# A change to a kernel

A Trainium2 kernel in Tile. Each change is traced through the code before it is run; then its result is given, and at the end why.

## The inputs

From the reference program:

~~~python
D_MODEL = 1024
BATCH = 1
SEQ = 256
DEPTH = 2
N_MIXERS = 2
EPS = 1e-6
LRU_WIDTH = 1280
LRU_BLOCKS = 10
LRU_BLOCK_W = LRU_WIDTH // LRU_BLOCKS
LRU_CONV = 4
LRU_C = 8.0
N_HEADS = 16
HEAD_DIM = 64
N_KV = 4
GROUP = N_HEADS // N_KV
N_BRANCH = 3
CMP_BLOCK = 32
CMP_STRIDE = 16
CMP_HIDDEN = 256
SEL_BLOCK = 64
N_SELECT = 8
WINDOW = 512
Q_BLOCK = 64
FORCED_BONUS = 1e4
NEG = -1e30
Q_COLS = N_HEADS * HEAD_DIM
KV_COLS = 2 * N_KV * HEAD_DIM
NSA_IN = Q_COLS + N_BRANCH * KV_COLS + N_BRANCH * N_HEADS
D_FF = 3072
FFN_CONV = 3
GRID_W = 64
CTX_LEN = 256
CONV_W = 512
CONV_K = 31
NA_HEADS = 8
NA_W = NA_HEADS * HEAD_DIM
NA_KH_MAX = 8
NA_KW = 16
NA_QCW = 16
NA_KCW = 32
NA_NCB = GRID_W // NA_QCW
GQA_Q_HEADS = 8
GQA_KV_HEADS = 2
GQA_Q_W = GQA_Q_HEADS * HEAD_DIM
GQA_KV_W = GQA_KV_HEADS * HEAD_DIM
Q_BLOCK_2 = 128
FFN_HIDDEN = ((8 * D_MODEL + 767) // 768) * 256
ROPE_THETA = 10000.0
NEG_2 = -1e30
IN_WIDTH = sum(IN_SPLITS)
_drawn_inputs = setup_inputs
def setup_inputs(seed=0):
    out = dict(first_inputs(seed))
    for name, value in second_inputs(seed + 1).items():
        if name != "x":
            out[name + "_2"] = value
    return out
def setup_inputs(seed=0):
    import zlib
    import numpy as np
    out = dict(_drawn_inputs(seed))
    spreads = {}
    factors = {'lru_gate_b': 3.116,
     'nsa_cmp_b1': 8.0,
     'ffn_conv_b': 3.666,
     'b_mod_2': 4.288,
     'norm1_g_2': 6.2,
     'norm2_g_2': 2.696,
     'conv_b_2': 8.0,
     'conv_ln_g_2': 6.082,
     'conv_ln_b_2': 8.0,
     'na_rpb_2': 8.0,
     'q_norm_g_2': 8.0,
     'k_norm_g_2': 8.0}
    for name, (base, spread) in spreads.items():
        noise = np.random.default_rng([zlib.crc32(name.encode()), seed]).standard_normal(out[name].shape)
        drawn = base * np.exp(spread * noise) if base else spread * noise
        out[name] = __import__('jax').numpy.asarray(drawn.astype(out[name].dtype))
    for name, factor in factors.items():
        out[name] = (out[name] * factor).astype(out[name].dtype)
    return out
~~~

## The kernel

This version passes the check below. Parts that the changes do not touch are left out, as marked.

~~~python
import numpy as np
import concourse.bass as bass
import concourse.tile as tile
from concourse import mybir
F32 = mybir.dt.float32
F32R = mybir.dt.float32r
AF = mybir.ActivationFunctionType
ALU = mybir.AluOpType
PSUM = bass.MemoryType.PSUM
EPS = 1e-6
NEG = -1e30
T = 256
NH = 16
SLOPES = [2.0 ** (-8.0 * (i + 1) / NH) for i in range(NH)]
VEC = {}
_n = 0
for _name, _c in (
    ("lru_g", 8), ("lru_cw", 40), ("lru_cb", 10), ("lru_gb", 20), ("lru_a", 10),
    ("nsa_g", 8), ("cmp_pos", 32), ("ffn_g", 16), ("ffn_cw", 144), ("ffn_cb", 48),
    ("fin_g", 8), ("b_mod", 96), ("n1_g", 16), ("n2_g", 16), ("cw", 248), ("cb", 8),
    ("ln_g", 8), ("ln_b", 8), ("qn", 2), ("kn", 2), ("fin2_g", 8),
):
    VEC[_name] = (_n, _c)
    _n += _c
NV = _n
CST = {}
# ... lines 27 to 31 left out
NC_ = _n
def head_order():
    return [((2 * p + hf) * 4 + r) for p in range(2) for r in range(4) for hf in range(2)]
def constants():
    c = np.zeros((128, NC_), np.float32)
    def put(name, a):
        o, n = CST[name]
        c[:, o:o + n] = np.asarray(a, np.float32).reshape(128, n)
# ... lines 40 to 49 left out
    put("slp", np.tile(np.array([SLOPES[h] for h in head_order()], np.float32), (128, 1)))
# ... lines 51 to 65 left out
    tt = np.arange(256)
# ... lines 67 to 81 left out
def out_pieces(w, groups):
    out, k = [], 0
    for n in groups:
        out.append(w[128 * k:128 * (k + n)].reshape(n, 128, n, 1024 // n).transpose(2, 1, 0, 3).reshape(n, 128, 1024))
        k += n
    return np.concatenate(out)
def mtiles(w, tiles):
    cols = np.concatenate(tiles)
    return w[:, cols].reshape(8, 128, len(tiles), 128).transpose(2, 1, 0, 3).reshape(len(tiles), 128, 1024)
def tcols(start, n):
    return [np.arange(start + 128 * i, start + 128 * i + 128) for i in range(n)]
def wide(w, cols):
    return w[:, cols].reshape(8, 128, len(cols)).transpose(1, 0, 2).reshape(128, -1)
# ... lines 95 to 98 left out
    def xt(x):
        return np.ascontiguousarray(x.reshape(T, 8, 128).transpose(2, 1, 0))
# ... lines 101 to 104 left out
    def put(name, a):
        o, n = VEC[name]
        vec[:, o:o + n] = np.asarray(a).reshape(n, 128).T
# ... lines 108 to 138 left out
    def kvc(br, kv):
        return 1024 + br * 512 + kv * 256
# ... lines 141 to 171 left out
        tiles = tcols(gk_, 1)
# ... lines 173 to 192 left out
def build(tc, A, out, stop=99):
# ... lines 194 to 196 left out
    copy = nc.scalar.copy
    mm = nc.tensor.matmul
    tt = nc.vector.tensor_tensor
    stt = nc.vector.scalar_tensor_tensor
    ts = nc.vector.tensor_scalar
    AX = mybir.AxisListType.X
    def pool(name, bufs=1, side="left", **kw):
        return tc.tile_pool(name=name, bufs=bufs, side=side, reuse_waits="tile", **kw)
    with ExitStack() as es:
        cp = es.enter_context(pool("cp"))
        wp = es.enter_context(pool("wp"))
        sp = es.enter_context(pool("sp"))
        x = cp.tile([128, 8, T], F32, name="x")
        vec = cp.tile([128, NV], F32, name="vec")
        cst = cp.tile([128, NC_], F32, name="cst")
# ... lines 212 to 214 left out
        def late_loads():
            nc.sync.dma_start(cst, A["cst"])
            nc.sync.dma_start(vec[:, VEC["nsa_g"][0]:NV], A["vec"][:, VEC["nsa_g"][0]:NV])
        def V(name, i, n=1):
            o = VEC[name][0] + i
            return vec[:, o:o + n]
        def C(name, a=0, b=None):
            o, n = CST[name]
            return cst[:, o + a:o + (n if b is None else b)]
        ident = C("ident")
        one2 = C("ones")
        epst = cp.tile([128, 1], F32, name="epst")
        nc.vector.memset(epst, EPS)
        mods = [[cp.tile([128, 48], F32, name=f"mod{l}{s}") for s in range(2)] for l in range(2)]
        extra, wturn = [], [0]
        def wtile(ap, w=1024):
            raw = wp.tile([128, 1024], F32, name="raw", tag="raw", bufs=3)
            nc.sync.dma_start(raw[:, :w], ap)
            i = wturn[0] % (3 + len(extra))
            wturn[0] += 1
            pl = wp if i < 3 else extra[i - 3]
            nb = 3 if i < 3 else extra.count(pl)
            h = pl.tile([128, 1024], F32R, name="wh", tag="wh", bufs=nb)
            l = pl.tile([128, 1024], F32R, name="wl", tag="wl", bufs=nb)
            copy(h[:, :w], raw[:, :w])
            tt(l[:, :w], raw[:, :w], h[:, :w].bitcast(F32), op=ALU.subtract)
            return h[:, :w], l[:, :w]
        def mview(ch, k):
            return [c.rearrange("p (k c) -> p k c", k=k) for c in ch]
        def mtile(ap):
            return mview(wtile(ap), 8)
        def mm3(ps, w, xx, start, stop):
            mm(ps, w[0], xx[0], start=start, stop=False, skip_group_check=True)
            mm(ps, w[0], xx[1], start=False, stop=False, skip_group_check=True)
            return mm(ps, w[1], xx[0], start=False, stop=stop, skip_group_check=True)
        def mm3_halves(pss, ws, xs, first=True):
            for j, (a, b) in enumerate(((0, 0), (0, 1), (1, 0))):
                for hf in range(2):
                    r = slice(hf * 64, hf * 64 + 64)
                    inst = mm(pss[hf], ws[a][r], xs[b][r], start=first and j == 0, stop=j == 2, skip_group_check=True)
            return inst
        def proj(ps, ch, xs, n=slice(0, T), first=True):
            for k in range(8):
                last = mm3(ps, [c[:, k] for c in ch], [a[:, k, n] for a in xs], first and k == 0, k == 7)
            return last
        def bc(ap, n):
            return ap.unsqueeze(1).to_broadcast([ap.shape[0], n, ap.shape[1]])
        def v2(ps):
            return ps.rearrange("p (a t) -> p a t", a=2)
        def rsqrt_small(pl, src, n, scale, nm):
            r = pl.tile([128, n], F32, name=nm, bufs=2)
            v = pl.tile([128, n], F32, name=nm + "v", bufs=2)
            t = pl.tile([128, n], F32, name=nm + "t", bufs=2)
            act(r, src, AF.Sqrt, scale=scale, bias=epst)
            ts(v, src, scale, EPS, op0=ALU.mult, op1=ALU.add)
            nc.vector.reciprocal(r, r)
            tt(t, r, r, op=ALU.mult)
            tt(t, t, v, op=ALU.mult)
            ts(t, t, -0.5, 1.5, op0=ALU.mult, op1=ALU.add)
            tt(r, r, t, op=ALU.mult)
            return r
        def col_sums(ps, o, src, first, last, ncols=T):
            for t in range(ncols // 128):
                mm(ps[:, o + 2 * t:o + 2 * t + 2], src[:, 128 * t:128 * t + 128], one2, start=first and t == 0,
                   stop=last, skip_group_check=True)
        def spread(ps, r, c0, ntok, first=True):
            for t in range(ntok):
                last = mm(ps[:, 128 * t:128 * t + 128], r[:, c0 + 2 * t:c0 + 2 * t + 1].to_broadcast([128, 128]), ident,
                          start=first and t == 0, stop=True, skip_group_check=True)
            return last
        def behind(inst):
            return ExitStack() if inst is None else tc.issue_after(inst.ins)
# ... lines 287 to 290 left out
        def mm_ps(nm="mm"):
            return pmm.tile([128, 512], F32, name=nm, tag="mm", bufs=3)
        def ac_ps(nm="ac"):
            return pmm.tile([128, 512], F32, name=nm, tag="ac", bufs=4)
        xgh = p1.tile([128, 8, T], F32R, name="xgh")
        xgl = p1.tile([128, 8, T], F32R, name="xgl")
        xs = (xgh, xgl)
        class Norm:
            def __init__(self, gname, gi):
                self.g, self.gi = gname, gi
                self.ps = mm_ps("nps")
            def pair(self, i):
# ... lines 303 to 306 left out
                if i == 0:
                    self.acc = p1.tile([128, 2, T], F32, name="sqa2")
                    act(self.acc, x[:, 0:2], AF.Square)
                    return
                sq = sp.tile([128, 2, T], F32, name="sq", bufs=2)
# ... lines 312 to 316 left out
            def finish(self, inst):
                with tc.issue_after(inst.ins):
                    for k in range(2):
                        col_sums(self.ps, 0, self.acc[:, k], k == 0, False)
                        col_sums(self.ps, 0, self.sq[:, k], False, k == 1)
                self.tok = rsqrt_small(sp, self.ps[:, 0:4], 4, 1.0 / 1024, "rt")
                spread(self.ps[:, 256:512], self.tok, 0, 2)
                self.rstd = sp.tile([128, T], F32, name="rstd", bufs=2)
                copy(self.rstd, self.ps[:, 256:512])
        def out_mm(acc, w, y, m, first, last):
            return mm3(acc[m // 2][:, (m % 2) * T:(m % 2) * T + T], [c[:, m * 128:m * 128 + 128] for c in w], y,
                first and m % 2 == 0, last)
        def out_proj(acc, ws, ys, first, last, on_pair=None):
            if not last:
                for w, y, f in zip(ws, ys, (first, False)):
# ... lines 332 to 341 left out
        def out_acc():
            return [ac_ps(f"oacc{i}") for i in range(4)]
        def finish(t=None):
            nc.sync.dma_start(out, x if t is None else t)
        def fold_gains(l, s):
            mv = mods[l][s]
            stt(mv[:, 8:16], mv[:, 8:16], 1.0, V("n1_g", 8 * l, 8), op0=ALU.add, op1=ALU.mult)
            if (l, s) != (1, 1):
                stt(mv[:, 32:40], mv[:, 32:40], 1.0, V("n2_g", 8 * l, 8), op0=ALU.add, op1=ALU.mult)
        def modulation():
            ct = p1.tile([128, 8, 2], F32, name="ct")
            nc.sync.dma_start(ct, A["cT"])
            cs = p1.tile([128, 8, 32], F32, name="cs")
            nc.gpsimd.memset(cs, 0.0)
            th = p1.tile([128, 8, 2], F32, name="cth")
# ... lines 357 to 359 left out
            def steps(l):
                for g in range(3):
                    ps = pmm.tile([128, 512], F32, name="gm", tag="gm", bufs=1)
                    for k in range(8):
                        w = p1.tile([128, 2048], F32, name="gw_", bufs=2)
# ... lines 365 to 369 left out
                    gs = p1.tile([128, 512], F32, name="gs", bufs=1)
                    copy(gs, ps)
                    pt = pmm.tile([128, 512], F32, name="gm", tag="gm", bufs=1)
# ... lines 373 to 381 left out
        GEMV = (6, 0, 0, 8, 8)
        with pool("lru") as lp:
# ... lines 384 to 388 left out
            hgb = lp.tile([128, 20], F32, name="hgb")
            ts(hgb, V("lru_gb", 0, 20), 0.5, None, op0=ALU.mult)
            z1 = lp.tile([128, 10], F32, name="z1")
            z2 = lp.tile([128, 10], F32, name="z2")
            z3 = lp.tile([128, 10], F32, name="z3")
            sp4 = lp.tile([128, 10], F32, name="sp4")
# ... lines 395 to 410 left out
            for i in range(2):
                xp = lp.tile([128, 2, 260], F32, name=f"xp{i}")
                nc.vector.memset(xp[:, :, 0:4], 0.0)
                xps.append(xp)
            xc = lp.tile([128, 10, T], F32, name="xc")
            tr = lp.tile([128, 10, T], F32, name="tr")
            ti = lp.tile([128, 10, T], F32, name="ti")
            aa = lp.tile([128, 10, T], F32, name="aa")
            yb = lp.tile([128, 10, T], F32, name="yb")
            def split2(src):
                h = lp.tile([128, 2, T], F32R, name="s2h", bufs=2)
                l = lp.tile([128, 2, T], F32R, name="s2l", bufs=2)
                copy(h, src)
                tt(l, src, h.bitcast(F32), op=ALU.subtract)
                return h, l
            def gate_w(i):
                n = 1024 if i < 2 else 512
                raw = wp.tile([128, 1024], F32, name="raw", tag="raw", bufs=3)
                nc.sync.dma_start(raw[:, :n], A["lru_gw"][:, 1024 * i:1024 * i + n])
                h = lp.tile([128, 1024], F32R, name="gwh", bufs=2)
                l = lp.tile([128, 1024], F32R, name="gwl", bufs=2)
                copy(h[:, :n], raw[:, :n])
                tt(l[:, :n], raw[:, :n], h[:, :n].bitcast(F32), op=ALU.subtract)
                return [c.rearrange("p (n g d) -> p n g d", n=4, g=2) for c in (h, l)]
# ... lines 435 to 496 left out
        def modulate(n):
            for _ in range(n):
                next(gemv, None)
        with tc.high_priority(offset=-100000):
# ... lines 501 to 503 left out
        def conv_ffn(l, nm, next_norm, middle=iter(())):
            with pool(f"ffn{l}") as fp:
                apads = []
                for i in range(2):
                    ap = fp.tile([128, 2, 258], F32, name=f"apad{i}")
# ... lines 509 to 512 left out
                for j in range(13):
                    cur = None
                    if j < 12:
# ... lines 516 to 526 left out
                        cv = fp.tile([128, 2, T], F32, name="cv", bufs=2)
# ... lines 528 to 537 left out
                        fh = fp.tile([128, 2, T], F32R, name="fh", bufs=2)
                        fl = fp.tile([128, 2, T], F32R, name="fl", bufs=2)
# ... lines 540 to 552 left out
        nm = conv_ffn(0, nm, lambda: Norm("nsa_g", 0))
# ... lines 554 to 556 left out
        with pool("nsa") as np_, ExitStack() as ph:
            px = ph.enter_context(pool("nsx"))
            hrtok = np_.tile([128, 4], F32, name="hrtok")
            w2 = np_.tile([128, 256], F32, name="w2")
            b1t = np_.tile([1, 512], F32, name="b1t")
            on64 = np_.tile([1, 64], F32, name="on64")
# ... lines 563 to 565 left out
            kzh = np_.tile([128, 2, 2, T], F32R, name="kzh")
            kzl = np_.tile([128, 2, 2, T], F32R, name="kzl")
            kcz = np_.tile([128, 2, 32], F32, name="kcz")
            nc.gpsimd.memset(kcz, 0.0)
            blk = px.tile([128, 2, 16, 64], F32, name="blk")
            nc.gpsimd.memset(blk, 0.0)
            hz = px.tile([128, 2, 2, 4, 32], F32, name="hz")
            nc.gpsimd.memset(hz, 0.0)
            def in_pair(t0):
                ps = mm_ps()
                for i in range(2):
                    last = proj(ps[:, i * T:i * T + T], mtile(A["nsa_in"][t0 + i]), xs, first=i == 0)
                    if t0 + i == 0:
                        nm.finish(last)
                        ts(hrtok, nm.tok, 0.5, None, op0=ALU.mult)
                return ps
            for kv in range(2):
                ps = in_pair(2 * kv)
                st = px.tile([128, 2, T], F32, name="st", bufs=2)
                tt(st, v2(ps), bc(nm.rstd, 2), op=ALU.mult)
                bk = px.tile([128, 2, 2, T], F32, name=f"bk{kv}")
# ... lines 587 to 597 left out
            def compress_part(q):
                w1 = []
                for kv in range(2):
                    raw = px.tile([128, 1024], F32, name="w1r", bufs=3)
                    nc.sync.dma_start(raw, A["cmp_w1"][kv, q])
                    w1.append(raw.rearrange("p (j c) -> p j c", j=4))
                for j in range(4):
                    for kv in range(2):
                        mm(ph_ps[kv * 64:kv * 64 + 64, 0:T], blk[:, kv, 4 * q + j], w1[kv][:, j],
                           start=q == 0 and j == 0, stop=False, skip_group_check=True)
            def keys(br):
                ps = in_pair(4 + 2 * br)
                kf = px.tile([128, 2, T], F32, name="kf")
                tt(kf, v2(ps), bc(nm.rstd, 2), op=ALU.mult)
                copy(kzh[:, :, br], kf)
                tt(kzl[:, :, br], kf, kzh[:, :, br].bitcast(F32), op=ALU.subtract)
            vs = np_.tile([128, 2, 2, T], F32, name="vs")
            gts = np_.tile([128, 2, 48], F32, name="gts")
# ... lines 616 to 629 left out
            qf = np_.tile([128, 8, T], F32, name="qf")
            qh = np_.tile([128, 8, T], F32R, name="qh")
            ql = np_.tile([128, 8, T], F32R, name="ql")
            def queries(j):
                query_parts(j, in_pair(8 + 2 * j))
            def query_parts(j, ps):
                for i in range(2):
                    m = 2 * j + i
                    stt(qf[:, m], ps[:, i * T:i * T + T], C("qsc", m, m + 1), nm.rstd, op0=ALU.mult, op1=ALU.mult)
                s = slice(2 * j, 2 * j + 2)
                copy(qh[:, s], qf[:, s])
                tt(ql[:, s], qf[:, s], qh[:, s].bitcast(F32), op=ALU.subtract)
            keys(0)
            compress_part(0)
# ... lines 644 to 652 left out
            hid = px.tile([128, T], F32, name="hid")
# ... lines 654 to 657 left out
            ht = px.tile([128, 2, 64], F32, name="ht")
# ... lines 659 to 672 left out
            vc = np_.tile([128, 2, 64], F32, name="vc")
            pvc = ac_ps("pvc")
            for p in range(2):
                for i in range(2):
                    mm(pvc[:, p * 64:p * 64 + 64], hz[:, i, p].rearrange("p a b -> p (a b)"),
                       w2[:, 128 + i * 64:192 + i * 64], start=i == 0, stop=i == 1)
            copy(vc, pvc[:, 0:128].rearrange("p (a b) -> p a b", a=2))
            values(0)
            values(1)
# ... lines 682 to 684 left out
            pcz = pa_.tile([128, 2, 2, 8, 32], F32, name="pcz")
            nc.gpsimd.memset(pcz, 0.0)
            pct = pa_.tile([128, 4, T], F32, name="pct")
            def cmp_attention(p):
                hs = slice(8 * p, 8 * p + 8)
                for q in range(2):
# ... lines 691 to 694 left out
                    sc = pa_.tile([128, 8, 16], F32, name="sc", bufs=2)
# ... lines 696 to 698 left out
                    mx = pa_.tile([128, 8], F32, name="cmx", bufs=2)
                    nc.vector.tensor_reduce(mx, sc, axis=AX, op=ALU.max)
                    tt(sc, sc, mx.unsqueeze(2).to_broadcast([128, 8, 16]), op=ALU.subtract)
                    act(sc, sc, AF.Exp)
                    nc.vector.tensor_reduce(mx, sc, axis=AX, op=ALU.add)
# ... lines 704 to 707 left out
            def cmp_transpose(p):
                for q in range(2):
                    ptc = ac_ps("ptc")
                    for i in range(2):
                        nc.tensor.transpose(ptc[:, 128 * i:128 * i + 128],
                                            pcz[:, q, p, 4 * i:4 * i + 4].rearrange("p a b -> p (a b)"), ident)
                    copy(pct[:, 2 * p:2 * p + 2, q * 128:q * 128 + 128], ptc[:, 0:256].rearrange("p (a b) -> p a b", a=2))
            dist = C("dist")
            qs = (qh, ql)
            def scores(i):
                p = i // 4
                p0 = pa_.tile([128, 2, 2, 128], F32, name="p0", bufs=3)
                p1_ = pa_.tile([128, 2, 2, T], F32, name="p1", bufs=3)
                mx = pa_.tile([128, 2, 2, 2], F32, name="mx", bufs=3)
                ls = pa_.tile([128, 2, 2, 2], F32, name="ls", bufs=3)
# ... lines 723 to 750 left out
            def flip(p0, p1_):
                pta = pa_.tile([128, 2, 2, T], F32, name="pta", bufs=2)
                ptb = pa_.tile([128, 2, 2, 128], F32, name="ptb", bufs=2)
                tb = ac_ps("tb")
                for hf in range(2):
                    ta = ac_ps("ta")
                    for br in range(2):
                        nc.tensor.transpose(ta[:, br * T:br * T + 128], p0[:, hf, br], ident)
                        nc.tensor.transpose(ta[:, br * T + 128:br * T + T], p1_[:, hf, br, 0:128], ident)
                        nc.tensor.transpose(tb[:, hf * 256 + br * 128:hf * 256 + br * 128 + 128],
                                            p1_[:, hf, br, 128:256], ident)
                    copy(pta[:, hf], v2(ta))
                copy(ptb, tb.rearrange("p (a b t) -> p a b t", a=2, b=2))
                return pta, ptb
            def outputs(i, pta, ptb):
# ... lines 766 to 774 left out
                for hf in range(2):
                    r0 = 32 * (2 * (i % 2) + hf)
                    mm(po[hf * 64:hf * 64 + 64, 0:T], vc[r0:r0 + 32, p], pct[r0:r0 + 32, i // 2],
                       start=False, stop=True, skip_group_check=True)
                copy(qh[:, i], po[:, 0:T])
                tt(ql[:, i], po[:, 0:T], qh[:, i].bitcast(F32), op=ALU.subtract)
            def others():
                for j in (2, 3):
                    ps = pmm.tile([128, 512], F32, name="gm", tag="gm", bufs=1)
# ... lines 784 to 792 left out
                for m in range(4):
                    po = pmm.tile([128, 512], F32, name="gm", tag="gm", bufs=1)
# ... lines 795 to 829 left out
        hh = bb.tile([128, 8, 512], F32R, name="hh")
        hl = bb.tile([128, 8, 512], F32R, name="hl")
        hs = (hh, hl)
        def norm_mod(src, r, l, s, which, gain=None):
            sh, sc = (0, 8) if which == 1 else (24, 32)
            n = slice(s * T, s * T + T)
            mv = mods[l][s]
            gain = mv[:, sc:sc + 8] if gain is None else gain
            for k in range(8):
                t = sp.tile([128, T], F32, name="nt", bufs=2)
                stt(t, src[:, k], gain[:, k:k + 1], r, op0=ALU.mult, op1=ALU.mult)
                act(hh[:, k, n], t, AF.Identity, bias=mv[:, sh + k:sh + k + 1])
                stt(hl[:, k, n], t, mv[:, sh + k:sh + k + 1], hh[:, k, n].bitcast(F32), op0=ALU.add, op1=ALU.subtract)
        class Stats:
            def __init__(self, src):
                self.src = src
                self.acc = sp.tile([128, T], F32, name="sqa", bufs=2)
            def tile(self, k):
                if k == 0:
                    act(self.acc, self.src[:, 0], AF.Square)
                    return
                sq = sp.tile([128, 2, T], F32, name="sq", bufs=2)[:, 0]
                act(sq, self.src[:, k], AF.Square)
                (nc.gpsimd if k < 7 else nc.vector).tensor_tensor(self.acc, self.acc, sq, op=ALU.add)
                if k == 1:
                    act(sp.tile([128, 1], F32, name="pre"), self.src[:, 0, 0:1], AF.Sqrt, scale=0.0, bias=epst)
            def finish(self, inst):
                self.sums(inst)
                return self.spread_out(None)
            def sums(self, inst, alloc=None):
                self.ps = (alloc or ac_ps)("sps")
                with behind(inst):
                    col_sums(self.ps, 0, self.acc, True, True)
                self.r = rsqrt_small(sp, self.ps[:, 0:4], 4, 1.0 / 1024, "rt")
            def spread_out(self, inst):
                with behind(inst):
                    self.spread = spread(self.ps[:, 256:512], self.r, 0, 2)
                return self.ps[:, 256:512]
        class FinalNorm:
            def __init__(self):
                self.ps = mm_ps("fps")
            def pair(self, i):
                for k in (2 * i, 2 * i + 1):
                    g = V("fin_g", k)
                    if k == 0:
                        self.acc = p1.tile([128, 2, T], F32, name="sqa2")
                    sq = sp.tile([128, 2, T], F32, name="sq", bufs=2) if k else self.acc
                    s1, s2 = sq[:, 0], sq[:, 1]
                    act(s1, x[:, k], AF.Square)
                    act(s2, x[:, k], AF.Square, scale=g)
                    if k:
                        tt(self.acc, self.acc, sq, op=ALU.add)
            def finish(self, inst):
# ... lines 883 to 886 left out
                ms = sp.tile([128, 4], F32, name="ms2")
# ... lines 888 to 894 left out
                self.gm = sp.tile([128, 8], F32, name="gm8")
                tt(self.gm, mods[0][0][:, 8:16], V("fin_g", 0, 8), op=ALU.mult)
            def apply(self):
                for k in range(8):
                    stt(x[:, k], x[:, k], V("fin_g", k), self.pb[:, 0:T], op0=ALU.mult, op1=ALU.mult)
        def context():
            with pool("cx0", side="right") as c0:
                cx = c0.tile([128, 8, T], F32, name="cx0")
                nc.sync.dma_start(cx, A["ctxT"])
                yield
                st = Stats(cx)
                for k in range(8):
                    st.tile(k)
                    yield
                st.sums(None, gm_ps)
                for _ in gemv:
                    pass
                yield
                norm_mod(cx, st.spread_out(None), 0, 1, 1)
                yield
        def gm_ps(nm):
            return pmm.tile([128, 512], F32, name=nm, tag="gm", bufs=1)
# ... lines 917 to 921 left out
        def mm_ps(nm="mm"):
            turn[0] += 1
            if turn[0] % 4 == 0:
                return pmm.tile([128, 512], F32, name=nm, tag="gm", bufs=1)
            return pmm.tile([128, 512], F32, name=nm, tag="mm", bufs=3)
        def begin(inst):
            fin.finish(inst)
            norm_mod(x, fin.pb[:, T:512], 0, 0, 1, fin.gm)
            return fin.spread
        if stop == 4:
            return finish()
        def out_group(aps, ys, l, gate, streams, N, after=None):
            nk = len(ys)
            pm_ = 8 // nk
            if after is None:
                for i, a in enumerate(aps):
                    w = mview(wtile(a), nk)
                    for j in range(pm_):
                        m = i * pm_ + j
                        ps = ac_ps("og")
                        for k in range(nk):
                            mm3(ps[:, 0:N], [c[:, k, j * 128:j * 128 + 128] for c in w], ys[k], k == 0, k == nk - 1)
                        for s, src in enumerate(streams):
                            stt(src[:, m], ps[:, s * T:s * T + T], mods[l][s][:, gate + m:gate + m + 1], src[:, m],
                                op0=ALU.mult, op1=ALU.add)
                return None
            ws = [mview(wtile(a), nk) for a in aps]
            stats = None
            for s in reversed(range(len(streams))):
                src = streams[s]
                before, stats = stats, Stats(src)
                n = slice(s * T, s * T + T)
                for m in range(8):
                    w, j = ws[m // pm_], m % pm_
                    ps = ac_ps("og")
                    for k in range(nk):
                        inst = mm3(ps[:, 0:T], [c[:, k, j * 128:j * 128 + 128] for c in w], [a[:, n] for a in ys[k]],
                                   k == 0, k == nk - 1)
                    stt(src[:, m], ps[:, 0:T], mods[l][s][:, gate + m:gate + m + 1], src[:, m],
                        op0=ALU.mult, op1=ALU.add)
                    stats.tile(m)
                    if before and m == 1:
                        after(s + 1, before.finish(inst))
            def begin(inst):
                after(0, stats.finish(inst))
                return stats.spread
            return begin
        def modulation_rows(gd, l):
            sc = []
            for s in range(2):
                cb = gd.tile([128, 1024], F32, name=f"cb{s}")
                nc.sync.dma_start(cb, A["cvec"][s:s + 1].to_broadcast([128, 1024]))
                th = gd.tile([128, 1024], F32, name="gj", bufs=1)
# ... lines 975 to 978 left out
            for m in range(48):
                w = gd.tile([128, 1024], F32, name="gr", bufs=2)
                nc.sync.dma_start(w, A["w_modT"][m])
                for s in range(2 if m < 16 else 1):
                    j = gd.tile([128, 1024], F32, name="gj", bufs=1)
# ... lines 984 to 989 left out
        PACE = ((2, 1, 4), (4, 4, 4))
        MS = ((1, 3), (1, 1))
        NF = ((3, 5, 9, 1), (7, 14, 24, 3))
        def proj_all(pss, chs, n, first=True):
            for k in range(8):
                for ps, ch in zip(pss, chs):
                    last = mm3(ps[:, n], [c[:, k] for c in ch], [a[:, k, n] for a in hs], first and k == 0, k == 7)
            return last
        @contextmanager
        def more_slots(n):
            before = extra[:]
            with pool("wx") as pl:
                extra.extend([pl] * n)
                yield
                extra[:] = before
        def layer(l, e_cv, begin, after):
            nq = 2 if l == 0 else 1
            NQ = nq * T
            W = A[f"w_in{l}"]
            def tile_proj(i, n, ps):
                proj(ps[:, 0:n], mtile(W[i]), hs, n=slice(0, n))
                return ps
            NTG = NF[l][2]
# ... lines 1013 to 1015 left out
            cvp = e_cv.enter_context(pool(f"cv{l}"))
            ofp = e_of.enter_context(pool(f"of{l}"))
            la = e_la.enter_context(pool(f"la{l}"))
            y = cvp.tile([128, 4, NQ], F32, name="y")
            of = [y] + [ofp.tile([128, 4, NQ], F32, name=f"of{b}") for b in (1, 2)]
            vv = la.tile([128, 4, 640], F32, name="vv")
            cwh = cvp.tile([128, 124], F32, name="cwh")
# ... lines 1023 to 1025 left out
            V_PIECES = ((0, 3), (3, 3), (6, 2))
            vch = [mview(wtile(A[f"w_v{l}"][0, :, 320 * k0:320 * (k0 + n)], 320 * n), n) for k0, n in V_PIECES]
            pv = [mm_ps(f"pv{q}") for q in range(4)]
            def v_mm(pv, q, chs, kk):
                n = slice(q * 128, q * 128 + 128)
                w, c = chs[kk // 3], kk % 3
                mm(pv[q][:, :320], hh[:, kk, n], w[0][:, c], start=kk == 0, stop=False)
                mm(pv[q][:, :320], hh[:, kk, n], w[1][:, c], start=False, stop=False)
                mm(pv[q][:, :320], hl[:, kk, n], w[0][:, c], start=False, stop=kk == 7)
# ... lines 1035 to 1044 left out
            for q in (2, 3, 0, 1):
                copy(vv[:, q, 0:320], pv[q][:, 0:320])
            if l == 0:
                fin.apply()
            with pool(f"gq{l}") as gp:
                raw = gp.tile([128, 5, 512], F32, name="raw5")
                pss = ac_ps("pss")
                first = [True]
                def head_sums(i, n, ps):
                    copy(raw[:, i, 0:n], ps[:, 0:n])
                    sq = gp.tile([128, 512], F32, name="hsq", bufs=1)
                    act(sq[:, 0:n], ps[:, 0:n], AF.Square)
                    for t in range(n // 128):
                        o = 8 * i + 2 * t
                        mm(pss[:, o:o + 2], sq[:, 128 * t:128 * t + 128], C("bones"), start=first[0], stop=True,
                           skip_group_check=True)
                        first[0] = False
# ... lines 1062 to 1064 left out
                qg8 = gp.tile([128, 1], F32, name="qg8")
                ts(qg8, V("qn", l), 0.125, None, op0=ALU.mult)
                gkz = [gp.tile([128, 512], F32R, name=f"gk{i}") for i in range(2)]
                if nq == 2:
                    rq = rsqrt_small(sp, pss[:, 0:40], 40, 1.0 / 64, "rq")
                else:
                    rq = sp.tile([128, 40], F32, name="rq0")
# ... lines 1072 to 1076 left out
                def head_norm(i):
# ... lines 1078 to 1086 left out
                    stt(rw, rw, V("kn", l) if i == 0 else qg8, pb[:, 0:n], op0=ALU.mult, op1=ALU.mult)
                    pr = ac_ps("pr")
                    mm(pr[:, 0:T], C("rotm"), raw[:, i, 0:T], start=True, stop=True)
                    t = gp.tile([128, 512], F32, name="hsq", bufs=1)
                    tt(t[:, 0:T], pr[:, 0:T], C("sin"), op=ALU.mult)
                    tt(raw[:, i, 0:T], raw[:, i, 0:T], C("cos"), op=ALU.mult)
                    tt(raw[:, i, 0:T], raw[:, i, 0:T], t[:, 0:T], op=ALU.add)
                head_norm(0)
                copy(gkz[0], raw[:, 0])
                tt(gkz[1], raw[:, 0], gkz[0].bitcast(F32), op=ALU.subtract)
                for i in range(1, 5):
                    head_norm(i)
# ... lines 1099 to 1103 left out
                for q in range(4):
                    copy(vv[:, q, 320:640], pv[q][:, 0:320])
                ups = []
                for c in range(4):
                    u = cvp.tile([128, nq, 286], F32, name=f"up{c}")
# ... lines 1109 to 1112 left out
                    th = la.tile([128, 512], F32, name="pp", bufs=4)
# ... lines 1114 to 1118 left out
                def tanh_gate(m, b):
                    def use(ps):
                        t = tgp.tile([128, NQ], F32, name="tg", bufs=NTG)
                        act(t, ps, AF.Tanh, scale=0.5)
                        tgs[m, b] = t
                    return 21 + 3 * m + b, NQ, use
                def gate(m, b):
                    if (m, b) not in tgs:
                        i, n, use = tanh_gate(m, b)
                        use(tile_proj(i, n, mm_ps("pg"))[:, 0:n])
                def products():
                    ahead = []
                    while True:
# ... lines 1132 to 1139 left out
                        if turn2[0] % 2:
                            ps = pmm.tile([128, 512], F32, name="gm", tag="gm", bufs=1)
# ... lines 1142 to 1149 left out
                def filler(n, inst):
                    with behind(inst):
                        for _ in range(n):
                            inst = next(units) or inst
                    return inst
                def conv_branch():
# ... lines 1156 to 1166 left out
                    mt = cvp.tile([128, 8], F32, name="mt")
# ... lines 1168 to 1171 left out
                    acc = lnp[0].tile([128, NQ], F32, name="lacc")
                    for c in range(4):
# ... lines 1174 to 1177 left out
                        sq = lnp[0].tile([128, 512], F32, name="lsq", bufs=3 - nq)
# ... lines 1179 to 1184 left out
                    yield
                    pr = ac_ps("prl")
                    spread(pr, r, 0, nt)
                    hg = cvp.tile([128, 8], F32, name="hg")
                    ts(hg[:, 0:4], V("ln_g", 4 * l, 4), 0.5, None, op0=ALU.mult)
                    ts(hg[:, 4:8], V("ln_b", 4 * l, 4), 0.5, None, op0=ALU.mult)
                    for c in range(4):
                        tt(y[:, c], pr[:, 0:NQ], y[:, c], op=ALU.mult)
                        sq = lnp[0].tile([128, 512], F32, name="lsq", bufs=3 - nq)
                        act(sq[:, 0:NQ], y[:, c], AF.Tanh, scale=hg[:, c:c + 1], bias=hg[:, 4 + c:5 + c])
# ... lines 1195 to 1198 left out
                def taps(n):
                    for _ in range(min(n, left[0])):
                        next(conv)
                        left[0] -= 1
                def scores(qs, ks_, st, q, ss):
                    ks = slice(0, 512) if st == 0 else slice(T, 512)
                    n0 = st * T + q * 128
                    return mm3_halves([s[:, 0:512 - ks.start] for s in ss], [a[:, n0:n0 + 128] for a in qs],
                                      [a[:, ks] for a in ks_])
                def softmax(s, bias, nk, pace):
                    p = la.tile([128, 512], F32, name="pp", bufs=4)
                    sm = la.tile([128, 8], F32, name="sm", bufs=6)
# ... lines 1211 to 1227 left out
                def flip(ps_, pts, q, nk, inst):
                    with behind(inst):
                        for p, pt in zip(ps_, pts):
                            tp = ac_ps("tp")
                            for k in range(0, nk, 128):
                                nc.tensor.transpose(tp[:, k:k + 128], p[:, k:k + 128], ident)
                            copy(pt[:, 0:nk // 128, q * 128:q * 128 + 128],
                                 tp[:, 0:nk].rearrange("p (k t) -> p k t", t=128))
                def values_out(pts, st, vcols, o):
                    po = ac_ps("po")
                    k0 = 0 if st == 0 else 2
                    for k in range(k0, 4):
                        for hf in range(2):
                            c = vcols[hf]
                            mm(po[hf * 64:hf * 64 + 64, 0:T], vv[:, k, c:c + 64], pts[hf][:, k - k0],
                               start=k == k0, stop=k == 3, skip_group_check=True)
                    copy(o[:, st * T:st * T + T], po[:, 0:T])
                late = []
                def attend(qs, ks_, vcols, o, bias, pace, nf):
                    for st in range(nq):
                        nk = 512 if st == 0 else T
                        pts = [la.tile([128, 4, T], F32, name="pt", bufs=4) for _ in range(2)]
                        for q in range(2):
                            ss = [mm_s("s") for _ in range(2)]
                            inst = scores(qs, ks_, st, q, ss)
                            ps_ = [softmax(ss[hf], bias[:, q, hf] if bias is not None and st == 0 else None, nk, pace)
                                   for hf in range(2)]
                            step(inst, nf)
                            late.append([1, lambda i, a=(ps_, pts, q, nk): flip(*a, i)])
                            if q == 1:
                                late.append([2, lambda i, a=(pts, st, vcols, o): values_out(*a)])
                def step(inst, nf):
                    inst = filler(nf, inst)
                    for e in late[:]:
                        e[0] -= 1
                        if e[0] == 0:
                            late.remove(e)
                            e[1](inst)
                def mm_s(nm):
                    return pmm.tile([128, 512], F32, name=nm, tag="mm", bufs=3)
                queue += [tanh_gate(m, b) for m in range(4) for b in range(3)][:NF[l][2]]
                def gq_split(i):
                    qh = gp.tile([128, NQ], F32R, name="gqh", bufs=2)
                    ql = gp.tile([128, NQ], F32R, name="gql", bufs=2)
                    copy(qh, raw[:, 1 + i, 0:NQ])
                    tt(ql, raw[:, 1 + i, 0:NQ], qh.bitcast(F32), op=ALU.subtract)
                    return qh, ql
                nxt = gq_split(0)
                for i in range(4):
                    cur = nxt
                    if i < 3:
                        nxt = gq_split(i + 1)
                    attend(cur, gkz, [256, 576], of[2][:, i], None, PACE[l][0], NF[l][0])
            with pool(f"na{l}") as gp:
                nas = {}
                def na_parts(i):
                    def use_k(ps):
                        kh = gp.tile([128, 512], F32R, name=f"nkh{i % 2}", bufs=1)
                        kl = gp.tile([128, 512], F32R, name=f"nkl{i % 2}", bufs=1)
                        copy(kh, ps)
                        tt(kl, ps, kh.bitcast(F32), op=ALU.subtract)
                        nas[i] = [(kh, kl)]
                    def use_q(ps):
                        qh = gp.tile([128, NQ], F32R, name="nqh", bufs=2)
                        ql = gp.tile([128, NQ], F32R, name="nql", bufs=2)
                        act(qh, ps, AF.Copy, scale=0.125)
                        stt(ql, ps, 0.125, qh.bitcast(F32), op0=ALU.mult, op1=ALU.subtract)
                        nas[i].append((qh, ql))
                    return [(13 + 2 * i, 512, use_k), (14 + 2 * i, NQ, use_q)]
# ... lines 1297 to 1300 left out
                for i in range(4):
# ... lines 1302 to 1304 left out
                    bias = gp.tile([128, 2, 2, T], F32, name="rpb", bufs=3 - nq)
# ... lines 1306 to 1309 left out
                    c0 = (i // 2) * 320 + (i % 2) * 128
                    attend(cur, ks_, [c0, c0 + 64], of[1][:, i], bias, PACE[l][1], NF[l][1])
                queue += rest
                while late:
# ... lines 1314 to 1316 left out
            e_la.close()
            ohp = e_oh.enter_context(pool(f"oh{l}", side="right"))
            def o_tile(nm):
                return ohp.tile([128, 4, NQ], F32R, name=nm, tag="o", bufs=5)
            def split(b):
                h, lo = o_tile(f"oh{b}"), o_tile(f"ol{b}")
                for c in range(4):
                    copy(h[:, c], of[b][:, c])
                    tt(lo[:, c], of[b][:, c], h[:, c].bitcast(F32), op=ALU.subtract)
                return h, lo
            osp = {b: split(b) for b in (2, 1)}
            e_of.close()
            if l == 0:
                cxt = e_cv.enter_context(pool("cx")).tile([128, 8, T], F32, name="cx")
                nc.sync.dma_start(cxt, A["ctxT"])
                streams[1:] = [cxt]
            sts = streams[:nq]
            with more_slots(MS[l][0]), pool(f"mg{l}") as mp:
                lnp[0] = mp
                yms = [mp.tile([128, 2, NQ], F32, name=f"ym{pr}") for pr in range(4)]
                def branch(pr, b, parts=None):
                    ym = yms[pr]
                    w = mview(wtile(A[f"w_br{l}"][pr, b]), 4)
                    for mi in range(2):
                        gate(2 * pr + mi, b)
                        tg = tgs[2 * pr + mi, b]
                        pb = ac_ps("pb")
                        for k in range(4):
                            inst = mm3(pb[:, 0:NQ], [c[:, k, mi * 128:mi * 128 + 128] for c in w],
                                [a[:, k] for a in osp[b]], k == 0, k == 3)
                        if b == 2:
                            last = stt(ym[:, mi], tg, 1.0, pb[:, 0:NQ], op0=ALU.add, op1=ALU.mult)
                        else:
                            stt(tg, tg, 1.0, pb[:, 0:NQ], op0=ALU.add, op1=ALU.mult)
                            last = tt(ym[:, mi], ym[:, mi], tg, op=ALU.add)
                        if parts is not None:
                            act(parts[0][:, mi], ym[:, mi], AF.Copy, scale=0.5)
                            stt(parts[1][:, mi], ym[:, mi], 0.5, parts[0][:, mi].bitcast(F32),
                                op0=ALU.mult, op1=ALU.subtract)
                        with tc.issue_after(last.ins), tc.issue_after(inst.ins):
                            if left[0]:
                                taps(PACE[l][2])
                            else:
                                next(conv, None)
                for pr in range(4):
                    for b in (2, 1):
                        branch(pr, b)
                for _ in conv:
                    pass
                osp[0] = split(0)
                for grp in range(2):
                    yh, yl = o_tile("yh"), o_tile("yl")
                    for i in range(2):
                        pr = 2 * grp + i
                        branch(pr, 0, (yh[:, 2 * i:2 * i + 2], yl[:, 2 * i:2 * i + 2]))
                    ys = [(yh[:, k], yl[:, k]) for k in range(4)]
                    st = out_group([A[f"w_out{l}"][4 * grp + k] for k in range(4)], ys, l, 16, sts, NQ,
                                   after=grp == 1 and (lambda s, r: norm_mod(streams[s], r, l, s, 2)) or None)
            e_oh.close()
            e_tg.close()
            with more_slots(MS[l][1]), pool(f"gd{l}") as gd, pool(f"ff{l}") as fp:
                rows = modulation_rows(gd, 1) if l == 0 else iter(())
                f0 = 0
                for nf in (4, 4, 4, 4, 2, 4):
                    gh = fp.tile([128, 4, NQ], F32R, name="gh", bufs=2)
                    gl = fp.tile([128, 4, NQ], F32R, name="gl", bufs=2)
                    tiles = []
                    for i in range(nf):
                        chs = [mtile(A[f"w_ffn_in{l}"][2 * (f0 + i) + j]) for j in range(2)]
                        pss = [mm_ps("fg"), mm_ps("fu")]
                        if f0 + i < 2:
# ... lines 1388 to 1392 left out
                            if i == 0:
                                sprd = st(last)
                                continue
                            proj_all(tiles[0][0] + pss, tiles[0][1] + chs, slice(0, T), first=nq == 1)
# ... lines 1397 to 1401 left out
                        for j, (pg, pu) in ready:
                            th = fp.tile([128, NQ], F32, name="fth", bufs=2)
# ... lines 1404 to 1406 left out
                            act(gh[:, j], th, AF.Copy, scale=0.5)
                            done = stt(gl[:, j], th, 0.5, gh[:, j].bitcast(F32), op0=ALU.mult, op1=ALU.subtract)
                            with tc.issue_after(done.ins):
                                for _ in range(3):
# ... lines 1411 to 1413 left out
                    if f0 == 22:
                        for _ in rows:
                            pass
                    st = out_group(aps, [(gh[:, k], gl[:, k]) for k in range(nf)], l, 40, sts, NQ,
                                   after if f0 == 22 else None)
            return st
        def last_norm(s, r):
            for k in range(8):
                stt(x[:, k], x[:, k], V("fin2_g", k), r, op0=ALU.mult, op1=ALU.mult)
                nc.sync.dma_start(out[:, k], x[:, k])
        streams = [x]
        with ExitStack() as e_cv:
            st = layer(0, e_cv, begin, lambda s, r: norm_mod(streams[s], r, 1, s, 1))
            if stop == 5:
                return finish()
            if stop == 6:
                return finish(streams[1])
        with pool("w2") as w2, ExitStack() as e_cv:
            extra[:] = [w2] * 2
            layer(1, e_cv, st, last_norm)(None)
_OUT = ((128, 8, T), "float32")
def kernel(**inputs):
# ... lines 1436 to 1439 left out
    arrays, A = {}, {}
    for name, a in d.items():
        a = np.ascontiguousarray(a)
        arrays[f"in_{name}"] = a
        A[name] = nc.dram_tensor(f"in_{name}", a.shape, mybir.dt.from_np(a.dtype), kind="ExternalInput").ap()
    out = nc.dram_tensor("out_0_dram", _OUT[0], F32, kind="ExternalOutput").ap()
# ... lines 1446 to 1451 left out
~~~

## The check

Each version is built for the chip and then run in the instruction-level simulator with its race detector on. The run must end, and the outputs must be finite and agree with the reference within bounds. A version can fail by a data race, a semaphore race, a deadlock, NaN or inf, wrong values, a read of memory that it has not written, or a refusal by the build. The simulator fills memory that was never written with NaN and refuses most reads of bytes that still belong to an earlier tile. Tile gives a tile its slot at its first write; tiles of one tag take their slots in the order in which the code first writes them, while other ready work may be reordered; a deadlock over slots is found when the kernel is built.

## Change 1, to the kernel above

~~~diff
--- before.py
+++ after.py
@@ -988,7 +988,7 @@
                 tt(mods[l][s][:, :n], mods[l][s][:, :n], V("b_mod", 48 * l, n), op=ALU.add)
                 fold_gains(l, s)
         PACE = ((2, 1, 4), (4, 4, 4))
-        MS = ((1, 3), (1, 1))
+        MS = ((0, 3), (1, 1))
         NF = ((3, 5, 9, 1), (7, 14, 24, 3))
         def proj_all(pss, chs, n, first=True):
             for k in range(8):
@@ -1317,13 +1317,17 @@
             e_la.close()
             ohp = e_oh.enter_context(pool(f"oh{l}", side="right"))
             def o_tile(nm):
-                return ohp.tile([128, 4, NQ], F32R, name=nm, tag="o", bufs=5)
+                return ohp.tile([128, 2, NQ], F32R, name=nm, tag="o", bufs=12)
             def split(b):
-                h, lo = o_tile(f"oh{b}"), o_tile(f"ol{b}")
-                for c in range(4):
-                    copy(h[:, c], of[b][:, c])
-                    tt(lo[:, c], of[b][:, c], h[:, c].bitcast(F32), op=ALU.subtract)
-                return h, lo
+                his, los = [], []
+                for i in range(2):
+                    h, lo = o_tile(f"oh{b}"), o_tile(f"ol{b}")
+                    for c in range(2):
+                        copy(h[:, c], of[b][:, 2 * i + c])
+                        tt(lo[:, c], of[b][:, 2 * i + c], h[:, c].bitcast(F32), op=ALU.subtract)
+                    his += [h[:, 0], h[:, 1]]
+                    los += [lo[:, 0], lo[:, 1]]
+                return his, los
             osp = {b: split(b) for b in (2, 1)}
             e_of.close()
             if l == 0:
@@ -1343,7 +1347,7 @@
                         pb = ac_ps("pb")
                         for k in range(4):
                             inst = mm3(pb[:, 0:NQ], [c[:, k, mi * 128:mi * 128 + 128] for c in w],
-                                [a[:, k] for a in osp[b]], k == 0, k == 3)
+                                [a[k] for a in osp[b]], k == 0, k == 3)
                         if b == 2:
                             last = stt(ym[:, mi], tg, 1.0, pb[:, 0:NQ], op0=ALU.add, op1=ALU.mult)
                         else:
@@ -1364,13 +1368,13 @@
                 for _ in conv:
                     pass
                 osp[0] = split(0)
+                ys = []
+                for pr in range(4):
+                    y = o_tile("yh"), o_tile("yl")
+                    branch(pr, 0, y)
+                    ys += [[a[:, k] for a in y] for k in range(2)]
                 for grp in range(2):
-                    yh, yl = o_tile("yh"), o_tile("yl")
-                    for i in range(2):
-                        pr = 2 * grp + i
-                        branch(pr, 0, (yh[:, 2 * i:2 * i + 2], yl[:, 2 * i:2 * i + 2]))
-                    ys = [(yh[:, k], yl[:, k]) for k in range(4)]
-                    st = out_group([A[f"w_out{l}"][4 * grp + k] for k in range(4)], ys, l, 16, sts, NQ,
+                    st = out_group([A[f"w_out{l}"][4 * grp + k] for k in range(4)], ys[4 * grp:4 * grp + 4], l, 16, sts, NQ,
                                    after=grp == 1 and (lambda s, r: norm_mod(streams[s], r, l, s, 2)) or None)
             e_oh.close()
             e_tg.close()
~~~

### Trace

1. Hunks in order.
 - `MS = ((0, 3), (1, 1))`: layer 0's first `more_slots` argument goes from 1 to 0. This touches pool `wx`, the list `extra`, and the tags `wh` and `wl`.
 - `o_tile`: `[128, 4, NQ]` with bufs=5 becomes `[128, 2, NQ]` with bufs=12, tag `o`, pool `oh{l}`.
 - `split`: builds two half tiles per part and returns two lists of four `[128, NQ]` views.
 - `branch`: `a[:, k]` becomes `a[k]` for `osp[b]`.
 - Merge tail: all four `branch(pr, 0, y)` calls now come before both `out_group` calls. The name `y` is rebound, and `ys` has eight entries sliced by `4 * grp`.

2. Split indices. For i=0, c=0,1 the code reads `of[b][:, 0]` and `of[b][:, 1]`; for i=1 it reads columns 2 and 3. `his` is then h0[:,0], h0[:,1], h1[:,0], h1[:,1], so `a[k]` for k=0..3 is the old column k. Each view is written by `copy(h[:, c], ...)` or by the `tt` before it is listed. Each is F32R with `[128, NQ]`, the shape that the matmul took before. All three keys of `osp` (2, 1, 0) come from `split`, so no caller is left with a tile where a list is expected. The operands agree.

3. Does rebinding `y` harm anything? `conv_branch` is a closure of `layer` and reads `y[:, c]`, the conv buffer. The assignment `y = o_tile("yh"), o_tile("yl")` follows `for _ in conv: pass`, so the generator is already exhausted and cannot read the tuple. `osp[0] = split(0)` reads `of[0]`, a reference held in the list `of`, and it also runs before the rebinding. The later `next(conv, None)` in `branch` yields nothing. Harmless.

4. Parts. `branch(pr, 0, y)` writes `parts[0][:, mi]` and `parts[1][:, mi]` for mi=0,1, which fits a dimension of 2. `ys` after pr=0 holds [yh0[:,0], yl0[:,0]] and [yh0[:,1], yl0[:,1]]; after pr=3 its length is 8. Group 0 takes entries 0..3 (pr 0 and 1) and group 1 takes 4..7 (pr 2 and 3), as before. In `out_group`, `mm3` indexes xx[0] and xx[1], or slices `a[:, n]` out of `[128, NQ]`. Both are valid.

5. Slots of tag `o`. The splits of 2, 1 and 0 take 4 + 4 + 4 = 12 slots. Tiles 13..20 are the y halves and reuse the eight slots of `osp[2]` and `osp[1]`. Their last readers are the `branch(pr, b)` matmuls with b in (2, 1), all written before the first `branch(pr, 0, ...)`. No y tile waits on a reader that comes later. No cycle here.

6. Space. In layer 0 NQ=512. Before, the tag took 5 × 8192 = 40960 B; after, 12 × 4096 = 49152 B, which is +8192. `wx` loses one `wh` and one `wl` of 4096 each, which is -8192. The merge phase is therefore level. In layer 1 NQ=256, 20480 becomes 24576, a growth of 4096. The total cannot be formed from the printed lines, since `constants` and several pools are partly left out.

7. Now the weight slots in layer 0. `extra` starts as `extra, wturn = [], [0]`. The printed lines that change it are in `more_slots` and `extra[:] = [w2] * 2`, and the latter runs only before layer 1. In layer 0's merge, `extra.extend([pl] * 0)` adds nothing, so `i = wturn[0] % 3` and every `wh` and `wl` comes from `wp` with bufs=3. Before the change the count was 3 + 1 = 4.

8. Who needs more than three at once? In `branch`, `w` is held while `gate` may take one weight tile for mi=0 and one for mi=1, three in all. Each `gate` tile ends with its own projection, and the next branch's `w` reuses a slot whose matmuls come earlier. That holds. For `out_group` of grp=0, `after` is None (`grp == 1 and (...) or None`); each `w` serves only its own `pm_` = 2 outputs, and the fourth tile waits for matmuls already written. That holds too.

9. `out_group` for grp=1 in layer 0: nk=4, pm_=2, two streams (x and cxt), and `after` is set. The line `ws = [mview(wtile(a), nk) for a in aps]` takes four weight tiles W0..W3 up front. The loop runs s=1 and then s=0, and each pass uses `ws[m // pm_]`:
 - s=1, m=0,1 read W0; m=2,3 read W1; m=4,5 read W2; m=6,7 read W3.
 - s=0, m=0,1 read W0 again, and so on to m=6,7 on W3.
 The four tiles go to three slots in rotation, so W3 takes W0's slot. W0 is released only after the s=0, m=1 matmuls. W3's first write, `copy(h[:, :w], raw[:, :w])`, waits for that release.

10. Can the s=0 matmuls on W0 run ahead of the s=1 matmuls on W3? Each m takes `ps = ac_ps("og")`, tag `ac` with bufs=4, and tiles of one tag are first written in code order. The s=0, m=0 tile is first written after those of s=1, m=6 and m=7. The s=1, m=6 tile is first written by `mm3` with W3. So W3 waits for W0's release, the release waits for s=0 m=0 and m=1, their `ac` tiles wait for s=1 m=6, and that one waits for W3. The cycle closes without any DMA or timing in it. Reordering of other ready work cannot break it, since each link is a slot, a first-write order or a data dependency.

11. Could the `raw` tag relieve it? `raw` has three slots, but W3's `raw` is only its source; the missing slot is in `wh`/`wl`. The s=0 reads of W0 also cover both streams' halves separately (`a[:, n]`), so they are real accesses of W0 and hold it.

12. Other places. The FFN's last group in layer 0 has `more_slots(3)`, six slots against four tiles, unchanged. Layer 1 has two `w2` slots plus one, six in all, and one stream. Only the layer 0 merge is short.

13. Weighing. Indices, shapes, the rebinding of `y` and the `o` slots all hold. The possible layer 1 space growth is unproved. The certain fault on the printed lines is four weight tiles held across two stream passes with three slots, a slot cycle that is found when the kernel is built. The forecast is a deadlock, met before any value is computed.

Verdict before the run: it deadlocks (chance of passing: 5 in 100).

### Result

The version deadlocked.

~~~text
DeadlockException: Deadlock detected!
Tile wh_12504 (needed by I-12506, InstTensorCopy from kernel.py::239) is waiting for a slot of tag 'wh' (without tag= or offset=, a tile's tag is its name) of pool 'wp' (bufs=3); all of that tag's slots are held by wh_12486, wh_12492, wh_12498.
Tile raw_12953 (needed by I-12954, InstDMACopy from kernel.py::232) is waiting for a slot of tag 'raw' (without tag= or offset=, a tile's tag is its name) of pool 'wp' (bufs=3); all of that tag's slots are held by raw_12502, raw_12844, raw_12850.
If the tiles on a line above must be live at the same time, raise bufs= for their tag or give some of them another tag.
  line 1450, in kernel: with tile.TileContext(nc, schedule_with_timeline_sim=True) as tc:
~~~

## Trying a fix

Steps 9 and 10 found it: wh_12504 is W3, and wh_12486, wh_12492 and wh_12498 are W0 to W2. Raw_12953 waits as a consequence, because raw_12502 is W3's source. The repair must release W0 without the s=0 pass and without the extra slot.

~~~diff
--- before.py
+++ after.py
@@ -946,7 +946,9 @@
                                 op0=ALU.mult, op1=ALU.add)
                 return None
-            ws = [mview(wtile(a), nk) for a in aps]
+            ws = None
             stats = None
             for s in reversed(range(len(streams))):
+                if ws is None or len(aps) > 3 + len(extra):
+                    ws = [mview(wtile(a), nk) for a in aps]
                 src = streams[s]
                 before, stats = stats, Stats(src)
~~~

With three slots, layer 0's merge now loads four weights per stream. W3 waits only for the s=1, m=0 and m=1 matmuls, and the s=0 tiles wait for earlier matmuls. The FFN tail keeps one load, four tiles in six slots. No space is added by the patch. The remaining risk is layer 1, where tag o grows by 4096 bytes, or a fault that the deadlock hid. Passing is likely. Chance of passing: 85 in 100.

The patched version passed the check.

The run confirms that the reload breaks the cycle in the build and gives right values; the patched version was not run on a chip. It is a cure, paid for by loading the four `w_out0` weights of the layer 0 merge's second group twice.

"must release W0 ... without the extra slot" is too strong: a fourth slot would break the cycle too, if its space were found. "W3 waits only for" holds for its slot; its copy also waits for `raw`. The FFN's four tiles rest on a left-out `aps`.

## Why change 1 failed

The deciding rules are the stated check's first-write order within a tag and the slot wait in the message: a slot is freed only after its tile's last read, and here that read was ordered behind the fourth tile. Before the change, the 3 + 1 = 4 slots from `wp` and `wx` let `out_group` keep all four tiles through both passes of the same loop.

On a chip. The build stops while the instructions are being ordered, so no program exists and nothing reaches a chip.

The trace in hindsight. Steps 9 and 10 decided it and hold, with the `ac` first-write order as the link. One sentence of step 11 is false: the s=0 reads of W0 take only the stream 0 half, since `n = slice(s * T, s * T + T)` slices the `ys` operands; the other half is read in the s=1 pass. Its conclusion, that these reads hold W0, stands. Recounted: step 6's +8192, -8192 and 4096 B, step 5's 12 + 8 tiles and step 12's six slots all stand. Step 7 rests on the printed changes of `extra`; the message's `bufs=3` and three holders fit it. Step 12's four FFN tiles rest on a left-out `aps`. The patched version keeps `bufs=12` and `MS = ((0, 3), (1, 1))` and passed, so the layer 1 growth that step 6 left open fits.

To carry over. When a change lowers a rotating weight pool's slot count, count the tiles a caller takes in one list before its loops and reads again in a second pass. Slots below that count deadlock if the second pass cannot start before the first has used the last tile.
